# A change to a kernel

A Trainium2 kernel in raw Bass. Each change is traced through the code before it is run; then its result is given, and at the end why.

## The inputs

From the reference program:

~~~python
D_MODEL = 1024
BATCH = 1
SEQ = 2048
DEPTH = 1
D_MIX = D_MODEL
A_HEADS = 4
A_HEAD_DIM = 128
A_WIDTH = A_HEADS * A_HEAD_DIM
CONV_K = 4
CHUNK = 64
B_Q_HEADS = 8
B_KV_HEADS = 2
B_HEAD_DIM = 64
B_GROUP = B_Q_HEADS // B_KV_HEADS
B_WIDTH = B_Q_HEADS * B_HEAD_DIM
B_KV_WIDTH = B_KV_HEADS * B_HEAD_DIM
WINDOW = 128
BLOCK = 128
IN_SIZES = (A_WIDTH, A_WIDTH, A_WIDTH, A_WIDTH, A_HEADS, A_HEADS,
            B_WIDTH, B_KV_WIDTH, B_KV_WIDTH, B_WIDTH)
IN_COLS = sum(IN_SIZES)
DEEPNORM_ALPHA = (2 * DEPTH) ** 0.25
DEEPNORM_BETA = (8 * DEPTH) ** -0.25
LN_EPS = 1e-5
RMS_EPS = 1e-6
L2_EPS = 1e-6
kernel_name = "hybrid_deltanet_swa_sink_alibi_deepnorm"
_drawn_inputs = setup_inputs
def setup_inputs(seed: int = 0) -> dict:
    key = jax.random.key(seed)
    ks = jax.random.split(key, 10)
    x = jax.random.normal(ks[0], (BATCH, SEQ, D_MODEL), jnp.float32)
    col_scale = np.concatenate([
        np.ones(2 * A_WIDTH), np.full(A_WIDTH, DEEPNORM_BETA), np.ones(A_WIDTH + 2 * A_HEADS),
        np.ones(B_WIDTH + B_KV_WIDTH), np.full(B_KV_WIDTH, DEEPNORM_BETA), np.ones(B_WIDTH)]).astype(np.float32)
    w_in = jax.random.normal(ks[1], (DEPTH, D_MODEL, IN_COLS), jnp.float32) * (D_MODEL ** -0.5) * jnp.asarray(col_scale)
    conv_w = jax.random.normal(ks[2], (DEPTH, CONV_K, 3 * A_WIDTH), jnp.float32) * (CONV_K ** -0.5)
    a_log = jnp.log(jax.random.uniform(ks[3], (DEPTH, A_HEADS), jnp.float32, 1.0, 16.0))
    dt = jnp.exp(jax.random.uniform(ks[4], (DEPTH, A_HEADS), jnp.float32, math.log(1e-3), math.log(1e-1)))
    dt_bias = dt + jnp.log(-jnp.expm1(-dt))
    norm_w = 1.0 + 0.02 * jax.random.normal(ks[5], (DEPTH, A_HEAD_DIM), jnp.float32)
    sinks = 0.5 * jax.random.normal(ks[6], (DEPTH, B_Q_HEADS), jnp.float32)
    w_out = jax.random.normal(ks[7], (DEPTH, D_MIX, D_MODEL), jnp.float32) * (D_MIX ** -0.5) * DEEPNORM_BETA
    ln_g = 1.0 + 0.02 * jax.random.normal(ks[8], (DEPTH, D_MODEL), jnp.float32)
    ln_b = 0.02 * jax.random.normal(ks[9], (DEPTH, D_MODEL), jnp.float32)
    return {"x": x, "w_in": w_in, "conv_w": conv_w, "a_log": a_log, "dt_bias": dt_bias,
            "norm_w": norm_w, "sinks": sinks, "w_out": w_out, "ln_g": ln_g, "ln_b": ln_b}
def setup_inputs(seed=0):
    import zlib
    import numpy as np
    out = dict(_drawn_inputs(seed))
    spreads = {}
    factors = {'norm_w': 23.83, 'sinks': 36.698, 'ln_g': 8.98, 'ln_b': 8.558}
    for name, (base, spread) in spreads.items():
        noise = np.random.default_rng([zlib.crc32(name.encode()), seed]).standard_normal(out[name].shape)
        drawn = base * np.exp(spread * noise) if base else spread * noise
        out[name] = __import__('jax').numpy.asarray(drawn.astype(out[name].dtype))
    for name, factor in factors.items():
        out[name] = (out[name] * factor).astype(out[name].dtype)
    return out
~~~

## The kernel

This version passes the check below. Parts that the changes do not touch are left out, as marked.

~~~python
import math
from contextlib import ExitStack
import numpy as np
import concourse.bass as bass
from concourse import mybir
F32 = mybir.dt.float32
F32R = mybir.dt.float32r
U8 = mybir.dt.uint8
ALU = mybir.AluOpType
ACT = mybir.ActivationFunctionType
P = 128
T = 2048
D = 1024
KT = D // P
AH = 4
CONV = 4
UNIT = 512
SBS = T // UNIT
CH = UNIT // P
NT = T // P
LEVELS = 6
PAIRS = 4
BD = 64
ALPHA = 2.0 ** 0.25
LN_EPS, RMS_EPS, L2_EPS = 1e-5, 1e-6, 1e-6
MASKED = -(2.0 ** 100)
EXP_LN_SET = "natural_log_exp_and_others"
N_CONST = 10
LOWEST = -3.0e38
COPY_AT = {4: [[0], [], [1], [2, 3]], 2: [[], [], [0], [1]], 0: [[]] * 4}
SPLIT_PARTS = ((0, 0), (0, 1), (1, 0))
LEVEL_FILL = [[(0, 2), (1, 2)], [(1, 4)], [(1, 4)], [(1, 5)], [(1, 5)], [(1, 4)],
              [(2, 4)], [(2, 4)], [(2, 4)], [(2, 4)], [(2, 4)], []]
RAW_COPY_AT = (0, 2, 5)
START_FILL = (6, 8, 5, 3)
STEP_FILL = [([(2, 4)], [(3, 3)], [(3, 1)])] + [([(3, 2)], [(3, 3)], [(3, 1)])] * (CH - 1)
END_FILL = 2
CONV_AT = [[], [(0, 0), (0, 1)], [(0, 2), (0, 3)], [(1, 0), (1, 1)], [(1, 2), (1, 3)], []]
V_CONV_AT = [(0, 1), (1, 2), (1, 2), (1, 0)]
class Counter:
    def __init__(self, sem, per, start=0):
        self.sem, self.per, self.start = sem, per, start
    def at(self, slot, k):
        h, sb = slot
        return h * (SBS * self.per) + (self.start + sb * self.per + k)
def n_keys(j, s, i):
    return P if s == 0 and i == 0 else 2 * P
def next_slot(slot):
    h, sb = slot
    return (h, sb + 1) if sb < SBS - 1 else (h + 1, 0)
def build_layer(nc, xT, x, w_in, w_ba, conv_w, a_log, dt_bias, norm_w, sinks, w_out, ln_g, ln_b,
                c_tri, c_ident, c_masks, c_dist, c_slope, y_spill, g_rows, out):
    ctx = ExitStack()
    with ctx:
        def sb(name, shape, dt=F32):
            return ctx.enter_context(nc.sbuf_tensor(name, shape, dt))
        def sem(name):
            return ctx.enter_context(nc.semaphore(name))
        def counter(name, per):
            return Counter(sem(name), per)
        from_one = []
        def sem_from_one(name):
            from_one.append(sem(name))
            return from_one[-1]
        def counter_from_one(name, per):
            return Counter(sem_from_one(name), per, start=1)
        bank = [ctx.enter_context(nc.psum_tensor(f"bank{i}", [P, 512], F32)) for i in range(8)]
        dense_bank = bank[0:2]
        half_bank = bank[2:4]
        turn_bank = bank[4:6]
        xr = sb("xr", [P, 2, KT, T], F32R)
        w = sb("w", [P, 4, 2, KT, P], F32R)
        w_raw = sb("w_raw", [P, 2, KT * P])
        ident = sb("ident", [P, P])
        tri = sb("tri", [P, P])
        eps = sb("eps", [P, 2])
        closed = sb("closed", [P, P])
        masks = sb("masks", [P, 1 + LEVELS, P], U8)
        first, levels = masks[:, 0], masks[:, 1:]
        ones = sb("ones", [P, P])
        convw_all = sb("convw_all", [P, AH + 1, 3, CONV])
        convw = sb("convw", [P, 3, CONV])
        normw = sb("normw", [P, 1])
        dtb = sb("dtb", [P, AH])
        alog = sb("alog", [P, AH])
        ba_raw = sb("ba_raw", [P, KT, 2 * AH])
        ba_w = sb("ba_w", [P, 2, KT, 2 * AH], F32R)
        G_, EG, BETA, NBETA, EKD, EGT = range(6)
        cols_all = sb("cols_all", [P, AH, 6, NT])
        cols = sb("cols", [P, 6, NT])
        sums_sq = sb("sums_sq", [P, 2, CH])
        conv_in = sb("conv_in", [P, 3, CONV - 1 + UNIT])
        kq = sb("kq", [P, 2, 2, UNIT])
        v_ch = sb("v_ch", [P, UNIT])
        z_raw = sb("z_raw", [P, UNIT])
        gate = sb("gate", [P, UNIT])
        np_buf = sb("np_buf", [P, 2, CH, P])
        n_buf, p_buf = np_buf[:, 0], np_buf[:, 1]
        work = sb("work", [P, 8, CH, P])
        decay, pt, y_inv, t_inv, k_dec, beta_v, o_tok, o_scaled = (work[:, i] for i in range(8))
        x_stage = [work[:, 2 * i:2 * i + 2].rearrange("p a t n -> p a (t n)") for i in range(4)]
        state = sb("state", [P, P])
        resid = sb("resid", [P, P])
        v_new = sb("v_new", [P, P])
        q_state = sb("q_state", [P, P])
        y_out = sb("y_out", [P, 2, UNIT])
        masks_raw = y_out[:].rearrange("p a n -> p (a n)")[:, 0:(1 + LEVELS) * P]
        pre = gate[:, 0:7 * AH * NT].rearrange("p (a h t) -> p a h t", a=7, h=AH)
        ba_ch = work[0:2 * AH, 4:8].rearrange("p a t n -> p (a t n)")
        g_turned = work[0:AH * NT, 7, 0]
        ea = sb("ea", [P, AH])
        ln_ss = sb("ln_ss", [P, 2, CH])
        r_k = sb("r_k", [P, CH])
        rq2 = sb("rq2", [P, CH])
        col_s = sb("col_s", [P, CH])
        nb_rk = sb("nb_rk", [P, CH])
        w_ks = sb("w_ks", [P, CH])
        kd_s = sb("kd_s", [P, CH])
        ss_o = sb("ss_o", [P, CH])
        rms_in = sb("rms_in", [P, CH])
        rms_ln = sb("rms_ln", [P, CH])
        rms_sum = sb("rms_sum", [P, CH])
        o_scale = sb("o_scale", [P, CH])
        k_ch = work[:, 0:4].rearrange("p a t n -> p (a t n)")
        v_tok = work[:, 4:8].rearrange("p a t n -> p (a t) n")
        q_in = [kq[:, i, 0] for i in range(2)]
        z_in = [kq[:, i, 1] for i in range(2)]
        score = conv_in[:].rearrange("p a n -> p (a n)")[:, 0:4 * 256].rearrange("p (r h n) -> p r h n", r=2, h=2)
        p_turned = [np_buf[:, i] for i in range(2)]
        bias = z_raw[:].rearrange("p (h n) -> p h n", h=2)
        dist = cols_all[:].rearrange("p h c t -> p (h c t)")[:, 0:2 * P]
        SLOPE, SINK, NSINK = range(3)
        pair_all = sb("pair_all", [P, PAIRS, 3, 2])
        pair = sb("pair", [P, 3, 2])
        row_max = sb("row_max", [P, CH, 2])
        neg_max = sb("neg_max", [P, CH, 2])
        row_sum = sb("row_sum", [P, CH, 2])
        sink_in = sb("sink_in", [P, CH, 2])
        sink_exp = sb("sink_exp", [P, CH, 2])
        denom = sb("denom", [P, CH, 2])
        denom_inv = sb("denom_inv", [P, CH, 2])
        wo_rows = [xr[:, :, 2 * (k % 4):2 * (k % 4) + 2, (k // 4) * UNIT:(k // 4 + 1) * UNIT] for k in range(KT)]
        y_split = [xr[:, :, :, D + i * P:D + (i + 1) * P] for i in range(2)]
# ... lines 144 to 175 left out
        prep_ready = counter("prep_ready", 2)
# ... lines 177 to 202 left out
        g_turn_done = sem("g_turn_done")
        g_turned_ready = sem("g_turned_ready")
        g_stored = sem("g_stored")
        g_row_in = counter("g_row_in", 16)
# ... lines 207 to 263 left out
        def halves(buf):
            return [buf[:, 0:2], buf[:, 2:4]]
        def tiles(b, n=CH):
            return b[:, 0:n * P].rearrange("p (t n) -> p t n", n=P)
        def per_tile(col, n=CH):
            return col.unsqueeze(2).to_broadcast([P, n, P])
        def settle(engine):
            engine.sem_inc(passed[engine], 1)
        def dense(c, sbn, steps, place=None):
            place = c if place is None else place
            for s in steps:
                k, part = divmod(s, 3)
                wp, xp = SPLIT_PARTS[part]
                ins = nc.tensor.matmul(dense_bank[c % 2][:], w[:, place, wp, k, :],
                                       xr[:, xp, k, sbn * UNIT:(sbn + 1) * UNIT],
                                       start=(s == 0), stop=(s == 3 * KT - 1))
            return ins
        def count_b(unit, c):
            j, s = unit
            if type(j) is int and j == 0:
                return 64 + 4 * s + c + 1
            return j * 8 + (72 + 2 * s + c + 1)
        def next_tiles(j, s):
            nxt = next_slot((j, s))
            if type(j) is int and j == 0 and s < SBS - 1:
                return nxt, [(0, "k"), (1, "v"), (2, "q"), (3, "z")]
            if type(j) is int and j == PAIRS - 1 and s == SBS - 1:
                return nxt, []
            return nxt, [(0, "q"), (1, "z")]
        def attention_units(engine, program):
            for s in range(SBS):
                program(0, s)
            with engine.Fori(1, PAIRS - 1) as j:
                for s in range(SBS):
                    program(j, s)
            for s in range(SBS):
                program(PAIRS - 1, s)
        block = ctx.enter_context(nc.Block())
        @block.sync
        def _(sp):
            for one in from_one:
                sp.sem_inc(one, 1)
            def load_x(n):
                sbn, k2 = divmod(n, 4)
                if n >= 4:
                    sp.wait_ge(x_split, n - 3)
                sp.dma_start(x_stage[n % 4],
                             xT[2 * k2 * P:(2 * k2 + 2) * P, sbn * UNIT:(sbn + 1) * UNIT]
                             .rearrange("(k p) t -> p k t", p=P)).then_inc(x_in[n % 4], 16)
            def load_w(c, tile):
                sp.dma_start(w_raw[:, c % 2], tile).then_inc(w_landed[c % 2], 16)
# ... lines 315 to 323 left out
            for n in range(4, 16):
                load_x(n)
            sp.wait_ge(g_turned_ready, 1)
            sp.dma_start(g_rows[0:AH * NT], g_turned).then_inc(g_stored, 16)
            sp.dma_start(g_rows[AH * NT:(AH + 1) * NT], g_turned[0:NT]).then_inc(g_stored, 16)
            with sp.Fori(0, AH) as h:
                def load_next_w(c):
                    sp.wait_ge(w_ready, h * 4 + (4 + c - 1))
                    settle(sp)
                    load_w(c, w_in[bass.ds(h * 4 + (4 + c), 1)].rearrange("a p n -> (a p) n"))
                def store_y(s):
                    sp.wait_ge(y_out_ready.sem, y_out_ready.at((h, s), 1))
                    settle(sp)
                    sp.dma_start(y_spill[bass.ds(h, 1), :, s * UNIT:(s + 1) * UNIT].rearrange("a p n -> (a p) n"),
                                 y_out[:, s % 2]).then_inc(y_spilled[s % 2], 16)
# ... lines 339 to 348 left out
            def attention_unit(j, s):
                if s == 0 and not (type(j) is int and j == PAIRS - 1):
                    for c in range(2):
                        sp.wait_ge(w_ready, j * 2 + (19 + c))
                        settle(sp)
                        load_w(c, w_in[bass.ds(j * 2 + (20 + c), 1)].rearrange("a p n -> (a p) n"))
                if type(j) is int and j == PAIRS - 1:
                    for k in ((0, 1), (2, 3, 4, 5), (6, 7), ())[s]:
                        load_wo(k)
# ... lines 358 to 366 left out
            def load_wo(k):
                if k < 2:
                    sp.wait_ge(w_ready, 25 + k)
                else:
                    sp.wait_ge(wo_split, k - 1)
                sp.dma_start(w_raw[:, k % 2], w_out[k]).then_inc(w_landed[k % 2], 16)
            y_tiles = y_spill.rearrange("c p (t n) -> t p c n", n=P)
            def load_y_tile(t, i):
                sp.dma_start(y_tile[i], y_tiles[bass.ds(t, 1)].rearrange("a p c n -> (a p) c n")).then_inc(y_in[i], 16)
            def load_x_tile(t, i):
                sp.dma_start(x_tile[i], x[bass.ds(t * P, P)]).then_inc(xt_in[i], 16)
# ... lines 378 to 384 left out
            def store_tile(t2, i):
                t = t2 * 2 + i
                sp.wait_ge(shifted, t + 1)
                settle(sp)
                sp.dma_start(out[bass.ds(t * P, P)], res[i]).then_inc(out_sent[i], 16)
            with sp.Fori(0, NT // 2 - 1) as t2:
                for i in range(2):
                    sp.wait_ge(y_low, t2 * 2 + (i + 1))
                    settle(sp)
                    load_y_tile(t2 * 2 + (2 + i), i)
                for i in range(2):
                    sp.wait_ge(res_ready, t2 * 4 + (2 * i + 2))
                    settle(sp)
                    load_x_tile(t2 * 2 + (2 + i), i)
                for i in range(2):
                    store_tile(t2, i)
            for i in range(2):
                store_tile(NT // 2 - 1, i)
            for i in range(2):
                sp.wait_ge(out_sent[i], 16 * NT // 2 + 1)
        @block.gpsimd
        def _(pool):
            def split(c, landed, count):
                hi = w[:, c, 0].rearrange("p k n -> p (k n)")
                lo = w[:, c, 1].rearrange("p k n -> p (k n)")
                pool.wait_ge(w_landed[c % 2], landed)
                settle(pool)
                nc.gpsimd.tensor_scalar(hi, w_raw[:, c % 2], 1.0, None, ALU.mult).then_inc(w_high, 1)
                pool.wait_ge(w_high, count)
                nc.gpsimd.tensor_tensor(lo, w_raw[:, c % 2], hi, ALU.subtract).then_inc(w_ready, 1)
            for n in range(4):
                split(n, 16 * (n // 2 + 1), n + 1)
            pool.wait_ge(const_in, 16 * N_CONST)
            pool.wait_ge(x_split, 16)
            with pool.Fori(0, AH) as h:
                def clear_t(s):
                    pool.wait_ge(y_ready.sem, y_ready.at((h, s), 0))
                    settle(pool)
                    nc.gpsimd.tensor_copy(t_inv, ident[:].unsqueeze(1).to_broadcast([P, CH, P]))\
                        .then_inc(t_cleared.sem, 1)
                def split_next(c):
                    pool.wait_ge(dense_done.sem, dense_done.at((h, 3), c + 1))
                    split(c, h * 32 + 16 * (2 + c // 2 + 1), h * 4 + (4 + c + 1))
                clear_t(0)
                clear_t(1)
                clear_t(2)
                split_next(0)
                split_next(1)
                split_next(2)
                clear_t(3)
                split_next(3)
            for c in range(2):
                pool.wait_ge(dense_done.sem, count_b((0, SBS - 1), c))
                split(c, 16 * 11, 21 + c)
            with pool.Fori(1, PAIRS - 1) as j:
                for c in range(2):
                    pool.wait_ge(dense_done.sem, count_b((j, SBS - 1), c))
                    split(c, j * 16 + 16 * 11, j * 2 + (21 + c))
            for k in range(KT):
                pool.wait_ge(w_landed[k % 2], 16 * (14 + k // 2))
                pool.wait_ge(dense_done.sem, count_b((PAIRS - 1, k // 4), 1))
                raw = w_raw[:, k % 2].rearrange("p (a n) -> p a n", a=2)
                nc.gpsimd.tensor_scalar(wo_rows[k][:, 0], raw, 1.0, None, ALU.mult).then_inc(wo_high, 1)
                pool.wait_ge(wo_high, k + 1)
                nc.gpsimd.tensor_tensor(wo_rows[k][:, 1], raw, wo_rows[k][:, 0], ALU.subtract).then_inc(wo_split, 1)
            pool.wait_ge(gb_in, 32)
            with pool.Fori(0, NT // 2) as t2:
                for i in range(2):
                    pool.wait_ge(normed, t2 * 2 + (i + 1))
                    nc.gpsimd.tensor_tensor(res[i], res[i], gain, ALU.mult).then_inc(scaled, 1)
                    pool.wait_ge(scaled, t2 * 2 + (i + 1))
                    nc.gpsimd.tensor_tensor(res[i], res[i], shift, ALU.add).then_inc(shifted, 1)
        @block.tensor
        def _(pe):
            def project_first(c):
                pe.wait_ge(w_ready, c + 1)
                if c >= 2:
                    pe.wait_ge(raw_copied.sem, c - 1)
                for k2 in range(4):
                    pe.wait_ge(x_split, k2 + 1)
                    ins = dense(c, 0, range(6 * k2, 6 * k2 + 6))
                ins.then_inc(dense_done.sem, 1)
            project_first(0)
            project_first(1)
            pe.wait_ge(const_ready, 4)
            for sbn in range(SBS):
                pe.wait_ge(x_split, 4 * (sbn + 1))
                for n in range(24):
                    k, part = divmod(n, 3)
                    wp, xp = SPLIT_PARTS[part]
                    last = nc.tensor.matmul(bank[2 + sbn][0:2 * AH], ba_w[:, wp, k, :],
                                            xr[:, xp, k, sbn * UNIT:(sbn + 1) * UNIT], start=(n == 0), stop=(n == 23))
                last.then_inc(ba_projected, 1)
            project_first(2)
            for i in range(NT):
                pe.wait_ge(ba_copied, i // CH + 1)
                last = nc.tensor.transpose(bank[6][:, i * 8:(i + 1) * 8], ba_ch[:, i * P:(i + 1) * P],
                                           ident[0:2 * AH, 0:2 * AH])
            last.then_inc(ba_done, 1)
            project_first(3)
            pe.wait_ge(g_ready, 1)
            g_cols = pre[:, 5].rearrange("p h t -> p (h t)")
            nc.tensor.matmul(bank[3][:, 0:AH * NT], tri[:], g_cols, start=True, stop=True).then_inc(g_sums, 1)
            nc.tensor.matmul(bank[4][:, 0:AH * NT], ones[:], g_cols, start=True, stop=True).then_inc(g_sums, 1)
            pe.wait_ge(g_copied, 1)
            nc.tensor.transpose(bank[5][0:AH * NT, 0:P], pre[:, 2].rearrange("p h t -> p (h t)"), ident[:])\
                .then_inc(g_turn_done, 1)
            def turn_o(unit):
                pe.wait_ge(o_scaled_ready.sem, o_scaled_ready.at(unit, 1))
                for i in range(CH):
                    ins = nc.tensor.transpose(bank[6][:, i * P:(i + 1) * P], o_scaled[:, i], ident[:])
                ins.then_inc(ot_done.sem, 1)
            def slot_program(h, s):
                me = (h, s)
                nxt = next_slot(me)
                sbn = (s + 1) % SBS
                par = s % 2
                done = [0, 0, 0, 0]
                def fill(c, n):
                    a = done[c]
                    if a == 0:
                        if sbn == 0:
                            pe.wait_ge(w_ready, h * 4 + (4 + c + 1))
                        if c >= 2:
                            pe.wait_ge(raw_copied.sem, raw_copied.at(nxt, c - 1))
                        else:
                            pe.wait_ge(raw_copied.sem, raw_copied.at(me, c + 3))
                    ins = dense(c, sbn, range(a, a + n))
                    done[c] = a + n
                    if done[c] == 24:
                        ins.then_inc(dense_done.sem, 1)
                pe.wait_ge(prep_ready.sem, prep_ready.at(me, 1))
                if s > 0:
                    pe.wait_ge(o_ready.sem, o_ready.at(me, 0))
                    pe.wait_ge(state_ready.sem, state_ready.at(me, 0))
                for i in range(CH):
                    ins = nc.tensor.transpose(bank[5][:, i * P:(i + 1) * P], kq[:, par, 0, i * P:(i + 1) * P], ident[:])
                ins.then_inc(ktok_done.sem, 1)
                for i in range(CH):
                    ins = nc.tensor.transpose(bank[7][:, i * P:(i + 1) * P], kq[:, par, 1, i * P:(i + 1) * P], ident[:])
                ins.then_inc(qtok_done.sem, 1)
                for hf in range(2):
                    for i in range(2):
                        t = 2 * hf + i
                        ins = nc.tensor.matmul(half_bank[hf][:, i * 256:(i + 1) * 256],
                                               kq[:, par, 0, t * P:(t + 1) * P], kq[:, par, :, t * P:(t + 1) * P],
                                               start=True, stop=True)
                    ins.then_inc(kk_done.sem, 1)
                    if hf == 0 and s > 0:
                        turn_o((h, s - 1))
                fill(0, START_FILL[0])
                pe.wait_ge(prep_ready.sem, prep_ready.at(me, 2))
                pe.wait_ge(y_out_ready.sem, y_out_ready.at(me, 0))
                for i in range(CH):
                    ins = nc.tensor.transpose(bank[6][:, i * P:(i + 1) * P], v_ch[:, i * P:(i + 1) * P], ident[:])
                ins.then_inc(vtok_done.sem, 1)
                fill(0, START_FILL[1])
                for hf in range(2):
                    pe.wait_ge(zp_ready.sem, zp_ready.at(me, 2 * hf + 2))
                    for i in range(2):
                        ins = nc.tensor.transpose(half_bank[hf][:, i * P:(i + 1) * P], p_buf[:, 2 * hf + i], ident[:])
                    ins.then_inc(zt_done.sem, 1)
                fill(0, START_FILL[2])
                for hf in range(2):
                    pe.wait_ge(t1_ready.sem, t1_ready.at(me, hf + 1))
                    for i in range(2):
                        ins = nc.tensor.transpose(half_bank[hf][:, i * P:(i + 1) * P], t_inv[:, 2 * hf + i], ident[:])
                    ins.then_inc(y1_done.sem, 1)
                fill(0, START_FILL[3])
                for l in range(LEVELS):
                    for hf in range(2):
                        if l == 0:
                            pe.wait_ge(y1_copied.sem, y1_copied.at(me, hf + 1))
                        else:
                            pe.wait_ge(y_ready.sem, y_ready.at(me, 2 * (l - 1) + hf + 1))
                        for i in range(2):
                            t = 2 * hf + i
                            ins = nc.tensor.matmul(half_bank[hf][:, i * P:(i + 1) * P], n_buf[:, t], y_inv[:, t],
                                                   start=True, stop=True)
                        ins.then_inc(p_done.sem, 1)
                        if l > 0:
                            if l == 1:
                                pe.wait_ge(k_dec_ready.sem, k_dec_ready.at(me, 1))
                            for i in range(2):
                                ins = nc.tensor.transpose(turn_bank[hf][:, i * P:(i + 1) * P],
                                                          y_inv[:, 2 * hf + i], ident[:])
                            ins.then_inc(turn_done.sem, 1)
                    for c, n in LEVEL_FILL[2 * l]:
                        fill(c, n)
                    for hf in range(2):
                        pe.wait_ge(p_copied.sem, p_copied.at(me, 2 * l + hf + 1))
                        if l > 0:
                            pe.wait_ge(t_copied.sem, t_copied.at(me, 2 * (l - 1) + hf + 1))
                        for i in range(2):
                            t = 2 * hf + i
                            ins = nc.tensor.matmul(half_bank[hf][:, i * P:(i + 1) * P], t_inv[:, t], p_buf[:, t],
                                                   start=True, stop=True)
                        ins.then_inc(yy_done.sem, 1)
                    for c, n in LEVEL_FILL[2 * l + 1]:
                        fill(c, n)
                for i in range(CH):
                    if i == 0:
                        pe.wait_ge(beta_v_ready.sem, beta_v_ready.at(me, 1))
                        if s == 0:
                            pe.wait_ge(state_zeroed, h + 1)
                    pe.wait_ge(state_ready.sem, state_ready.at(me, i))
                    nc.tensor.matmul(bank[5][:, 0:P], kq[:, par, 0, i * P:(i + 1) * P], state[:],
                                     start=True, stop=True).then_inc(ks_done.sem, 1)
                    nc.tensor.matmul(bank[6][:, 0:P], kq[:, par, 1, i * P:(i + 1) * P], state[:],
                                     start=True, stop=True).then_inc(qs_done.sem, 1)
                    for c, n in STEP_FILL[i][0]:
                        fill(c, n)
                    if i == 0:
                        pe.wait_ge(y_ready.sem, y_ready.at(me, 2 * LEVELS))
                    pe.wait_ge(resid_ready.sem, resid_ready.at(me, i + 1))
                    nc.tensor.matmul(bank[5][:, 0:P], y_inv[:, i], resid[:], start=True, stop=True)\
                        .then_inc(tr_done.sem, 1)
                    for c, n in STEP_FILL[i][1]:
                        fill(c, n)
                    pe.wait_ge(v_new_ready.sem, v_new_ready.at(me, i + 1))
                    nc.tensor.matmul(bank[5][:, 0:P], k_dec[:, i], v_new[:], start=True, stop=True)\
                        .then_inc(kv_done.sem, 1)
                    nc.tensor.matmul(bank[7][:, 0:P], pt[:, i], v_new[:], start=True, stop=True)\
                        .then_inc(o_done.sem, 1)
                    for c, n in STEP_FILL[i][2]:
                        fill(c, n)
                fill(3, END_FILL)
                assert done == [24] * 4, done
                if s == SBS - 1:
                    turn_o(me)
            with pe.Fori(0, AH) as h:
                for s in range(SBS):
                    slot_program(h, s)
            def attention_unit(j, s):
                me = (j, s)
                nxt, kinds = next_tiles(j, s)
                todo = 24 * len(kinds)
                sbn = (s + 1) % SBS
                done = [0]
                def fill(n):
                    for _ in range(min(n, todo - done[0])):
                        c, step = divmod(done[0], 24)
                        if step == 0:
                            if sbn == 0:
                                pe.wait_ge(w_ready, j * 2 + (21 + c))
                            pe.wait_ge(raw_copied.sem, count_b(nxt, c) - 2)
                        ins = dense(c, sbn, [step], place=kinds[c][0])
                        done[0] += 1
                        if step == 23:
                            ins.then_inc(dense_done.sem, 1)
                first = type(j) is int and j == 0 and s == 0
                def scores(i):
                    qt = s * CH + i
                    k0 = max(qt - 1, 0) * P
                    n = (qt + 1) * P - k0
                    for hd in range(2):
                        rows = slice(hd * BD, (hd + 1) * BD)
                        if i >= 2:
                            pe.wait_ge(max_ready.sem, max_ready.at(me, 2 * (i - 2) + hd + 1))
                        nc.tensor.matmul(bank[2 + 2 * (i % 2) + hd][:, 0:n], q_in[s % 2][rows, i * P:(i + 1) * P],
                                         k_ch[rows, k0:k0 + n], start=True, stop=True).then_inc(score_done.sem, 1)
                def turn(i):
                    pe.wait_ge(p_scaled.sem, p_scaled.at(me, 2 * i + 2))
                    if i > 0:
                        pe.wait_ge(p_turned_ready.sem, p_turned_ready.at(me, i))
                    for hd in range(2):
                        for kb in range(1 if (s, i) == (0, 0) else 2):
                            q = 2 * hd + kb
                            ins = nc.tensor.transpose(bank[6][:, q * P:(q + 1) * P],
                                                      score[:, i % 2, hd, kb * P:(kb + 1) * P], ident[:])
                    ins.then_inc(p_turn_done.sem, 1)
                def values(i):
                    qt = s * CH + i
                    kbs = [0] if qt == 0 else [0, 1]
                    pe.wait_ge(p_turned_ready.sem, p_turned_ready.at(me, i + 1))
                    for hd in range(2):
                        for kb in kbs:
                            ins = nc.tensor.matmul(bank[7][hd * BD:(hd + 1) * BD, i * P:(i + 1) * P],
                                                   v_tok[:, max(qt - 1, 0) + kb, hd * BD:(hd + 1) * BD],
                                                   p_turned[i % 2][:, 2 * hd + kb],
                                                   start=(kb == kbs[0]), stop=(kb == kbs[-1]))
                    ins.then_inc(pv_done.sem, 1)
                if type(j) is int and j == 0 and s == 0:
                    pe.wait_ge(moved, 4)
                else:
                    pe.wait_ge(raw_copied.sem, count_b(me, 2 if (type(j) is int and j == 0) else 0))
                if not first:
                    pe.wait_ge(max_ready.sem, max_ready.at(me, 0))
                    pe.wait_ge(p_turned_ready.sem, p_turned_ready.at(me, 0))
                if type(j) is int and j == 0:
                    for i in range(CH):
                        ins = nc.tensor.transpose(bank[6][:, i * P:(i + 1) * P], v_ch[:, i * P:(i + 1) * P], ident[:])
                    ins.then_inc(vt_done.sem, 1)
                scores(0)
                scores(1)
                f = todo // 24 * 3
                fill(2 * f)
                if type(j) is int and j == 0:
                    pe.wait_ge(vt_copied.sem, s + 1)
                turn(0)
                scores(2)
                fill(f)
                if not first:
                    pe.wait_ge(y_b_ready.sem, y_b_ready.at(me, 0))
                values(0)
                turn(1)
                scores(3)
                fill(f)
                values(1)
                turn(2)
                fill(f)
                values(2)
                turn(3)
                fill(f)
                values(3)
                fill(96)
            attention_units(pe, attention_unit)
            pe.wait_ge(wo_split, KT)
            def project_tiles(t2, first):
                for i in range(2):
                    pe.wait_ge(y_low, t2 * 2 + (i + 1))
                    for half in range(2):
                        if not first:
                            pe.wait_ge(res_ready, t2 * 4 + (2 * i + half - 3))
                        for n in range(3 * KT):
                            k, part = divmod(n, 3)
                            wp, yp = SPLIT_PARTS[part]
                            ins = nc.tensor.matmul(bank[2 * i + half][:], y_split[i][:, yp, k],
                                                   wo_rows[k][:, wp, half],
                                                   start=(n == 0), stop=(n == 3 * KT - 1))
                        ins.then_inc(proj_done, 1)
            project_tiles(0, True)
            with pe.Fori(1, NT // 2) as t2:
                project_tiles(t2, False)
        @block.scalar
        def _(act):
            for dst, src in ((ident[:], c_ident), (tri[:], c_tri), (ba_raw[:], w_ba), (masks_raw, c_masks),
                             (convw_all[:, 0:AH], conv_w), (normw[:], norm_w),
                             (dtb[:], dt_bias), (alog[:], a_log),
                             (pair_all[:, :, SLOPE], c_slope), (pair_all[:, :, SINK], sinks)):
                act.dma_start(dst, src).then_inc(const_in, 16)
            act.preload_act_table_set(EXP_LN_SET)
            def x_high_part(n):
                sbn, k2 = divmod(n, 4)
                act.wait_ge(x_in[n % 4], 16 * (n // 4 + 1))
                nc.scalar.activation(xr[:, 0, 2 * k2:2 * k2 + 2, sbn * UNIT:(sbn + 1) * UNIT], x_stage[n % 4], ACT.Copy)\
                    .then_inc(x_high, 1)
            def copy_raw(unit, c):
                act.wait_ge(dense_done.sem, dense_done.at(unit, c + 1))
                dst = conv_in[:, c, CONV - 1:] if c < 3 else z_raw[:]
                nc.scalar.activation(dst, dense_bank[c % 2][:], ACT.Copy).then_inc(raw_copied.sem, 1)
            for n in range(8):
                x_high_part(n)
            copy_raw((0, 0), 0)
            for n in range(8, 10):
                x_high_part(n)
            copy_raw((0, 0), 1)
            for n in range(10, 16):
                x_high_part(n)
            copy_raw((0, 0), 2)
            act.wait_ge(const_in, 16 * N_CONST)
            nc.scalar.activation(ea[:], alog[:], ACT.Exp).then_inc(pre_act, 1)
            act.wait_ge(pre_dve, 4)
            nc.scalar.activation(pre[:, 2], pre[:, 1], ACT.Exp, scale=-1.0).then_inc(pre_act, 1)
            nc.scalar.activation(pre[:, 3], pre[:, 6], ACT.Exp, scale=-1.0).then_inc(pre_act, 1)
            act.wait_ge(pre_act, 2)
            nc.scalar.activation(pre[:, 4], pre[:, 2], ACT.Ln, bias=1.0).then_inc(pre_act, 1)
            copy_raw((0, 0), 3)
            act.wait_ge(g_diff, 2)
            nc.scalar.activation(cols_all[:, :, EG], cols_all[:, :, G_], ACT.Exp).then_inc(pre_act, 1)
            nc.scalar.activation(cols_all[:, :, EKD], pre[:, 4], ACT.Exp).then_inc(pre_act, 1)
            nc.scalar.activation(cols_all[:, :, EGT], bank[4][:, 0:AH * NT].rearrange("p (h t) -> p h t", h=AH),
                                 ACT.Exp).then_inc(pre_act, 1)
            def prepare(unit, s):
                kq_s = kq[:, s % 2].rearrange("p a n -> p (a n)")
                act.wait_ge(conv_ready.sem, conv_ready.at(unit, 2))
                nc.scalar.activation(kq_s, kq_s, ACT.Silu).then_inc(prep_ready.sem, 1)
                act.wait_ge(conv_ready.sem, conv_ready.at(unit, 3))
                nc.scalar.activation(v_ch[:], v_ch[:], ACT.Silu).then_inc(prep_ready.sem, 1)
            def load_g_row(unit, row):
                rows = g_rows[bass.ds(row, CH)].rearrange("t n -> (t n)")
                act.dma_start(decay.rearrange("p t n -> p (t n)"), rows.partition_broadcast(P)).then_inc(g_row_in.sem, 16)
            act.wait_ge(g_stored, 32)
            load_g_row((0, 0), 0)
            prepare((0, 0), 0)
            def slot_program(h, s):
                me = (h, s)
                nxt = next_slot(me)
                if s == 0:
                    act.preload_act_table_set(EXP_LN_SET)
                def squares(a, turned, src, dst):
                    act.wait_ge(turned.sem, turned.at(me, 1))
                    for i in range(CH):
                        nc.scalar.activation(dst[:, i], src[:, i * P:(i + 1) * P], ACT.Square,
                                             accum_out=sums_sq[:, a, i:i + 1]).then_inc(kq_ss_ready.sem, 1)
                squares(0, ktok_done, bank[5], n_buf)
                act.wait_ge(kq_ss_ready.sem, kq_ss_ready.at(me, CH))
                nc.scalar.activation(ln_ss[:, 0], sums_sq[:, 0], ACT.Ln, bias=eps[:, 0:1]).then_inc(ln_ready.sem, 1)
                act.wait_ge(ln_ready.sem, ln_ready.at(me, 1))
                nc.scalar.activation(r_k[:], ln_ss[:, 0], ACT.Exp, scale=-0.5).then_inc(rk_ready.sem, 1)
                squares(1, qtok_done, bank[7], p_buf)
                act.wait_ge(gdiff_ready.sem, gdiff_ready.at(me, CH))
                nc.scalar.activation(decay, decay, ACT.Exp).then_inc(decay_ready.sem, 1)
                act.wait_ge(kq_ss_ready.sem, kq_ss_ready.at(me, 2 * CH))
                nc.scalar.activation(ln_ss[:, 1], sums_sq[:, 1], ACT.Ln, bias=eps[:, 0:1]).then_inc(ln_ready.sem, 1)
                act.wait_ge(ln_ready.sem, ln_ready.at(me, 2))
                nc.scalar.activation(rq2[:], ln_ss[:, 1], ACT.Exp, scale=-1.0).then_inc(rk_ready.sem, 1)
                for hf in range(2):
                    act.wait_ge(y1_done.sem, y1_done.at(me, hf + 1))
                    nc.scalar.activation(halves(y_inv)[hf], tiles(half_bank[hf], 2), ACT.Copy)\
                        .then_inc(y1_copied.sem, 1)
                act.wait_ge(zp_ready.sem, zp_ready.at(me, 4))
                load_g_row(nxt, h * NT + (s + 1) * CH)
                for l in range(LEVELS):
                    for hf in range(2):
                        act.wait_ge(p_done.sem, p_done.at(me, 2 * l + hf + 1))
                        nc.scalar.activation(halves(p_buf)[hf], tiles(half_bank[hf], 2), ACT.Copy)\
                            .then_inc(p_copied.sem, 1)
                        if l > 0:
                            act.wait_ge(turn_done.sem, turn_done.at(me, 2 * (l - 1) + hf + 1))
                            nc.scalar.activation(halves(t_inv)[hf], tiles(turn_bank[hf], 2), ACT.Copy)\
                                .then_inc(t_copied.sem, 1)
                    if l in RAW_COPY_AT:
                        c = RAW_COPY_AT.index(l)
                        act.wait_ge(tail_saved.sem, tail_saved.at(me, c + 1))
                        copy_raw(nxt, c)
                act.wait_ge(y_out_ready.sem, y_out_ready.at(me, 0))
                act.wait_ge(raw_copied.sem, raw_copied.at(me, 4))
                nc.scalar.activation(gate[:], z_raw[:], ACT.Silu).then_inc(gate_ready.sem, 1)
                act.wait_ge(y_ready.sem, y_ready.at(me, 2 * LEVELS))
                prepare(nxt, s + 1)
                act.preload_act_table_set(EXP_LN_SET)
                act.wait_ge(small.sem, small.at(me, 5))
                nc.scalar.activation(rms_ln[:], rms_in[:], ACT.Ln, bias=eps[:, 0:1]).then_inc(rms_ln_ready.sem, 1)
                act.wait_ge(small.sem, small.at(me, 6))
                nc.scalar.activation(o_scale[:], rms_sum[:], ACT.Exp, scale=-0.5).then_inc(o_scale_ready.sem, 1)
                copy_raw(nxt, 3)
            with act.Fori(0, AH) as h:
                for s in range(SBS):
                    slot_program(h, s)
            act.wait_ge(y_out_ready.sem, y_out_ready.at((AH, 0), 0))
            act.wait_ge(prep_ready.sem, prep_ready.at((AH, 0), 2))
            act.wait_ge(raw_copied.sem, raw_copied.at((AH, 0), 4))
            act.wait_ge(g_row_in.sem, g_row_in.at((AH, 0), 16))
            act.wait_ge(tail_saved.sem, 3 * (SBS * AH + 1))
            nc.scalar.activation(k_ch[:, 0:UNIT], conv_in[:, 0, CONV - 1:], ACT.Copy).then_inc(moved, 1)
            nc.scalar.activation(v_ch[:], conv_in[:, 1, CONV - 1:], ACT.Copy).then_inc(moved, 1)
            nc.scalar.activation(q_in[0], conv_in[:, 2, CONV - 1:], ACT.Copy).then_inc(moved, 1)
            nc.scalar.activation(z_in[0], z_raw[:], ACT.Copy).then_inc(moved, 1)
            def attention_unit(j, s):
                me = (j, s)
                nxt, kinds = next_tiles(j, s)
                sn = (s + 1) % SBS
                def copy_next(c):
                    act.wait_ge(dense_done.sem, count_b(nxt, c))
                    kind = kinds[c][1]
                    if kind == "v":
                        act.wait_ge(vt_done.sem, s + 1)
                    dst = {"k": k_ch[:, sn * UNIT:(sn + 1) * UNIT], "v": v_ch[:], "q": q_in[sn % 2], "z": z_in[sn % 2]}[kind]
                    nc.scalar.activation(dst, dense_bank[c % 2][:], ACT.Copy).then_inc(raw_copied.sem, 1)
                for i in range(CH):
                    keys = slice(0, n_keys(j, s, i))
                    act.wait_ge(nmax_ready.sem, nmax_ready.at(me, i + 1))
                    for hd in range(2):
                        sc = score[:, i % 2, hd, keys]
                        nc.scalar.activation(sc, sc, ACT.Exp, bias=neg_max[:, i, hd:hd + 1],
                                             accum_out=row_sum[:, i, hd:hd + 1]).then_inc(exp_ready.sem, 1)
                    act.wait_ge(sink_in_ready.sem, sink_in_ready.at(me, i + 1))
                    nc.scalar.activation(sink_exp[:, i], sink_in[:, i], ACT.Exp).then_inc(sink_exp_ready.sem, 1)
                    if i == CH - 1:
                        if type(j) is int and j == 0 and s == 0:
                            act.wait_ge(moved, 4)
                        else:
                            act.wait_ge(raw_copied.sem, count_b(me, 3 if (type(j) is int and j == 0) else 1))
                            act.wait_ge(y_b_ready.sem, y_b_ready.at(me, 0))
                        nc.scalar.activation(gate[:], z_in[s % 2], ACT.Silu).then_inc(gate_b_ready.sem, 1)
                        act.preload_act_table_set(EXP_LN_SET)
                    for c in COPY_AT[len(kinds)][i]:
                        copy_next(c)
            attention_units(act, attention_unit)
            def high(t2, i):
                act.wait_ge(y_in[i], t2 * 16 + 16)
                nc.scalar.activation(y_split[i][:, 0], y_tile[i], ACT.Copy).then_inc(y_high, 1)
            def inverse_deviation(t2, i):
                act.wait_ge(moments_ready, t2 * 2 + (i + 1))
                nc.scalar.activation(ln_var[:], moments[:, 1:2], ACT.Ln, bias=eps[:, 1:2]).then_inc(var_ready, 1)
                act.wait_ge(var_ready, t2 * 2 + (i + 1))
                nc.scalar.activation(rstd[:], ln_var[:], ACT.Exp, scale=-0.5).then_inc(rstd_ready, 1)
            high(0, 0)
            high(0, 1)
# ... lines 875 to 883 left out
        def _(dve):
            def x_low_part(n):
                sbn, k2 = divmod(n, 4)
                at = (slice(2 * k2, 2 * k2 + 2), slice(sbn * UNIT, (sbn + 1) * UNIT))
                dve.wait_ge(x_high, n + 1)
                nc.vector.tensor_tensor(xr[:, 1, at[0], at[1]], x_stage[n % 4], xr[:, 0, at[0], at[1]], ALU.subtract)\
                    .then_inc(x_split, 1)
# ... lines 891 to 930 left out
            def conv_v(unit, s, piece):
                step, half = divmod(piece, 2)
                conv(unit, s, 2, step, (half * UNIT // 2, (half + 1) * UNIT // 2), piece)
# ... lines 934 to 972 left out
            dve.wait_ge(g_turn_done, 1)
            nc.vector.tensor_copy(g_turned, bank[5][0:AH * NT, 0:P]).then_inc(g_turned_ready, 1)
            dve.wait_ge(masks_ready, 1)
            dve.wait_ge(pre_act, 7)
            dve.wait_ge(pre_dve, 8)
            def gated(unit, s):
                h = unit[0]
                dve.wait_ge(ot_done.sem, ot_done.at(unit, 1))
                dve.wait_ge(gate_ready.sem, gate_ready.at(unit, 1))
                dve.wait_ge(y_spilled[s % 2], h * 32 + (16 * (s // 2) + 1))
                nc.vector.scalar_tensor_tensor(y_out[:, s % 2], bank[6][:], normw[:], gate[:], ALU.mult, ALU.mult)\
                    .then_inc(y_out_ready.sem, 1)
# ... lines 985 to 988 left out
                def next_conv(c, step):
                    conv(nxt, (s + 1) % SBS, c, step)
                v_pieces = iter(range(2 * CONV))
                def next_v_pieces(n):
                    for _ in range(n):
                        conv_v(nxt, (s + 1) % SBS, next(v_pieces))
# ... lines 995 to 1090 left out
            def attention_unit(j, s):
                me = (j, s)
                if s == 0:
# ... lines 1094 to 1099 left out
                    dve.wait_ge(bias_ready, j * 2 + 2)
                if type(j) is int and j == 0:
                    dve.wait_ge(vt_done.sem, s + 1)
                    nc.vector.tensor_copy(v_tok[:, s * CH:(s + 1) * CH], tiles(bank[6])).then_inc(vt_copied.sem, 1)
# ... lines 1104 to 1120 left out
                def normalise_scores(i):
                    n = n_keys(j, s, i)
                    dve.wait_ge(exp_ready.sem, exp_ready.at(me, 2 * i + 2))
                    dve.wait_ge(sink_exp_ready.sem, sink_exp_ready.at(me, i + 1))
                    nc.vector.tensor_tensor(denom[:, i], row_sum[:, i], sink_exp[:, i], ALU.add).then_inc(denom_step.sem, 1)
                    dve.wait_ge(denom_step.sem, denom_step.at(me, 2 * i + 1))
                    nc.vector.reciprocal(denom_inv[:, i], denom[:, i]).then_inc(denom_step.sem, 1)
                    dve.wait_ge(denom_step.sem, denom_step.at(me, 2 * i + 2))
                    for hd in range(2):
                        p = score[:, i % 2, hd, 0:n]
                        nc.vector.tensor_scalar(p, p, denom_inv[:, i, hd:hd + 1], None, ALU.mult).then_inc(p_scaled.sem, 1)
                def copy_turned(i):
                    blocks = 1 if n_keys(j, s, i) == P else 2
                    view = lambda a: a.rearrange("p (h k) n -> p h k n", k=2)[:, :, 0:blocks]
                    dve.wait_ge(p_turn_done.sem, p_turn_done.at(me, i + 1))
                    if i >= 2:
                        dve.wait_ge(pv_done.sem, pv_done.at(me, i - 1))
                    nc.vector.tensor_copy(view(p_turned[i % 2]), view(tiles(bank[6]))).then_inc(p_turned_ready.sem, 1)
# ... lines 1139 to 1157 left out
            def low(t2, i):
                dve.wait_ge(y_high, t2 * 2 + (i + 1))
                nc.vector.tensor_tensor(y_split[i][:, 1], y_tile[i], y_split[i][:, 0], ALU.subtract).then_inc(y_low, 1)
# ... lines 1161 to 1185 left out
ORDER = ["xT", "x", "w_in", "w_ba", "conv_w", "a_log", "dt_bias", "norm_w", "sinks", "w_out", "ln_g", "ln_b",
# ... lines 1187 to 1227 left out
def kernel(**inputs):
# ... lines 1229 to 1232 left out
    args = [nc.dram_tensor(n, arrays[n].shape, mybir.dt.from_np(arrays[n].dtype), kind="ExternalInput").ap()
            for n in ORDER]
    y_spill = nc.dram_tensor("y_spill", (KT, P, T), F32, kind="Internal").ap()
    out = nc.dram_tensor("out", (T, D), F32, kind="ExternalOutput").ap()
    g_rows = nc.dram_tensor("g_rows", ((AH + 1) * NT, P), F32, kind="Internal").ap()
# ... lines 1238 to 1241 left out
~~~

## The check

Each version is built for the chip and then run in the instruction-level simulator with its race detector on. The run must end, and the outputs must be finite and agree with the reference within bounds. A version can fail by a data race, a semaphore race, a deadlock, NaN or inf, wrong values, a read of memory that it has not written, or a refusal by the build. The simulator fills memory that was never written with NaN and refuses most reads of bytes that still belong to an earlier tile. The race detector takes semaphore waits and drains, with what follows from them, as order. Queue order serves between TensorE's matmuls and transposes, except in the row-tile case below; on another engine it does not order a compute instruction's write after an earlier compute instruction's read, whatever the distance. It also counts as data races, when nothing orders them, two engines on one PSUM bank and 32-partition quadrant, reads included; two matmuls from different row tiles of one tiling mode into one bank and quadrant; and two Pool instructions in which different Q7 cores both read or both write the same 16 partitions, the cores being counted from each operand's start partition. A wait on an engine's compute instruction covers its earlier compute instructions. Most reads of SBUF or PSUM bytes last written under another tensor's name are refused, padding included.

## Change 1, to the kernel above

~~~diff
--- before.py
+++ after.py
@@ -35,6 +35,7 @@
 START_FILL = (6, 8, 5, 3)
 STEP_FILL = [([(2, 4)], [(3, 3)], [(3, 1)])] + [([(3, 2)], [(3, 3)], [(3, 1)])] * (CH - 1)
 END_FILL = 2
+TURN_O_AFTER = 1
 CONV_AT = [[], [(0, 0), (0, 1)], [(0, 2), (0, 3)], [(1, 0), (1, 1)], [(1, 2), (1, 3)], []]
 V_CONV_AT = [(0, 1), (1, 2), (1, 2), (1, 0)]
 class Counter:
@@ -489,6 +490,7 @@
             pe.wait_ge(g_copied, 1)
             nc.tensor.transpose(bank[5][0:AH * NT, 0:P], pre[:, 2].rearrange("p h t -> p (h t)"), ident[:])\
                 .then_inc(g_turn_done, 1)
+            pe.wait_ge(g_turned_ready, 1)
             def turn_o(unit):
                 pe.wait_ge(o_scaled_ready.sem, o_scaled_ready.at(unit, 1))
                 for i in range(CH):
@@ -530,7 +532,7 @@
                                                kq[:, par, 0, t * P:(t + 1) * P], kq[:, par, :, t * P:(t + 1) * P],
                                                start=True, stop=True)
                     ins.then_inc(kk_done.sem, 1)
-                    if hf == 0 and s > 0:
+                    if hf == TURN_O_AFTER and s > 0:
                         turn_o((h, s - 1))
                 fill(0, START_FILL[0])
                 pe.wait_ge(prep_ready.sem, prep_ready.at(me, 2))
@@ -764,9 +766,9 @@
             def load_g_row(unit, row):
                 rows = g_rows[bass.ds(row, CH)].rearrange("t n -> (t n)")
                 act.dma_start(decay.rearrange("p t n -> p (t n)"), rows.partition_broadcast(P)).then_inc(g_row_in.sem, 16)
+            prepare((0, 0), 0)
             act.wait_ge(g_stored, 32)
             load_g_row((0, 0), 0)
-            prepare((0, 0), 0)
             def slot_program(h, s):
                 me = (h, s)
                 nxt = next_slot(me)
~~~

### Trace

1. Hunks, in order.
 - `TURN_O_AFTER = 1`: a new constant.
 - `pe.wait_ge(g_turned_ready, 1)` is added on TensorE after the transpose into `bank[5]` and before the head loop; it touches one semaphore.
 - `if hf == TURN_O_AFTER and s > 0`: the transposes of the previous slot's `o_scaled` into `bank[6]` move from after the first half of the key products (`bank[2]`) to after the second (`bank[3]`).
 - On ScalarE `prepare((0, 0), 0)` moves ahead of `act.wait_ge(g_stored, 32)` and `load_g_row((0, 0), 0)`; it touches `kq[:, 0]`, `v_ch` and `prep_ready`.

2. What order did the old place of `prepare` supply? The chain ran: VectorE `tensor_copy(g_turned, bank[5]...)` → `g_turned_ready` → sync queue's two stores → `g_stored` 32 → ScalarE → `prep_ready` → TensorE `pe.wait_ge(prep_ready.sem, prep_ready.at(me, 1))` → transposes into `bank[5]`. With `prepare` first, `prep_ready` no longer implies that the copy out of `bank[5]` has finished. Slot (0,0) would then write `bank[5]` against VectorE's read, the same-bank collision that the Trainium skill's PSUM page describes. The added `pe.wait_ge(g_turned_ready, 1)` stands before `slot_program(0, 0)` and names the copy's own increment, so that order is restored directly.

3. Can the new TensorE wait hang? The copy waits for `g_turn_done`, incremented by the transpose just above the new wait. VectorE's lines 934 to 972 are left out, but the old chain already needed the copy before the first slot could start on TensorE, so nothing ahead of the copy can need slot work. `g_turned_ready` goes 0 to 1 once; sync and TensorE both wait for 1, and no clear is printed. No cycle.

4. Other PSUM banks in slot (0,0).
 - `bank[7]` has no earlier use in the printed lines.
 - `bank[2]` to `bank[5]` held the ba projections; `ba_copied` is waited to 15 // 4 + 1 = 4.
 - `bank[3]` then held the g sums. Any VectorE read of them ahead of the copy is covered by the new wait, since a wait covers that engine's earlier instructions; the reading lines themselves are left out.
 - `bank[4]` is read by ScalarE's `EGT` exponential, before `prepare` on that queue, so `prep_ready` covers it. Its next write is at level 1.

5. Does the early Silu touch live bytes? `kq` and `v_ch` are separate tensors, not parts of `work` or `gate`. The waits `conv_ready` 2 and 3 stay inside `prepare`, so the values exist. The `pre` view lies in `gate`, which `prepare` does not write. Slot (0,0) preloads the exp/ln set at `s == 0` before its Ln and Exp. This closes.

6. `g_turned` is `work[0:64, 7, 0]`, inside `o_scaled`, and two stores read it. Could VectorE overwrite it before they land? ScalarE still waits `g_stored` 32 before any slot instruction. `decay` for slot (0,0) comes from a ScalarE Exp after that wait, and the slot's output needs it, so the write follows the stores. The VectorE line is left out; the printed dependence is `decay_ready`.

7. The row load into `decay` still follows `g_stored` 32, so DRAM `g_rows` is complete when read. `g_row_in` receives the same 16 in the same sequence. `decay` shares bytes with `x_stage[0]`, whose last VectorE read precedes the copy that starts the store chain.

8. The moved `turn_o`, slot (h,1). Old order: products hf 0, `o_scaled_ready` for (h,0), transposes, products hf 1. Now hf 1 writes `bank[3]` without that wait. Who last used `bank[3]`? Level 5, hf 1 of slot (h,0): its result is read under `y_ready`, and TensorE waited `y_ready.at(me, 2 * LEVELS)`, count 12, in that slot's first step. ScalarE's copies of `bank[3]` precede the `yy` matmuls through `p_copied`. Free.

9. Does anything need `ot_done` before the second `kk_done`? The second products have no wait of their own, so `kk_done` only comes sooner, and `ot_done` needs only `o_scaled_ready`, as before. `gated` waits `ot_done` itself before reading `bank[6]`. The later `v_ch` transposes into `bank[6]` keep `y_out_ready.at(me, 0)`. Slots (h,2) and (h,3) repeat this; s = 0 skips it; the closing `turn_o(me)` at s = 3 is unchanged. One `ot_done` increment per slot remains.

10. Weighing: no fault was found. The riskiest new access is the first slot's write of `bank[5]` after the earlier `prep_ready`; `pe.wait_ge(g_turned_ready, 1)` closes it. What remains uncertain lies in left-out VectorE lines. The forecast is a pass.

Verdict before the run: it passes the check (chance of passing: 90 in 100).

### Result

The version passed the check.

## Why change 1 passed

A near version failed with a data race:

~~~text
PsumBankConflict: PSUM bank conflict (core 0): PE WRITE(bank5) and the earlier DVE READ(bank5) both use PSUM bank 5, partitions 0-31, and nothing orders them: the earlier instruction is DVE instruction #63 and engine PE is only synchronized with DVE instructions through #62.
Prior Instruction I-5369 : DVE TensorCopy wait:S[g_turn_done]>=1 out=[dt.float32@work_set+3584:[[4096, 64], [1, 128]]] in=[dt.float32@bank5_set:[[512, 64], [1, 128]]]  update:S[g_turned_ready]++1
[cut]
~~~

From that version to this one:

~~~diff
--- before.py
+++ after.py
@@ -491,4 +491,5 @@
             nc.tensor.transpose(bank[5][0:AH * NT, 0:P], pre[:, 2].rearrange("p h t -> p (h t)"), ident[:])\
                 .then_inc(g_turn_done, 1)
+            pe.wait_ge(g_turned_ready, 1)
             def turn_o(unit):
                 pe.wait_ge(o_scaled_ready.sem, o_scaled_ready.at(unit, 1))
~~~

The weak point is slot (0,0)'s first write of `bank[5]`. VectorE's `tensor_copy(g_turned, bank[5][0:AH * NT, 0:P])` reads that bank. TensorE then transposes `kq` into it after `pe.wait_ge(prep_ready.sem, prep_ready.at(me, 1))`. Before the change, ScalarE ran `prepare((0, 0), 0)` only after `act.wait_ge(g_stored, 32)`. The stores behind `g_stored` wait for `g_turned_ready`, so `prep_ready` implied that the copy had finished.

The change puts `prepare` first and cuts that chain. `pe.wait_ge(g_turned_ready, 1)` replaces it: TensorE waits for the copy's own increment before the head loop.

The near version lacks only that line. Its message names a PE write of bank 5 against DVE instruction #63, a TensorCopy that waits on `g_turn_done` and updates `g_turned_ready`; PE was synchronized with DVE only through #62. The PE instruction is not printed; likely it is slot (0,0)'s first transpose into `bank[5]`.

The deciding rule is the check's: two engines on one PSUM bank and 32-partition quadrant with no order between them fail. The Trainium skill's PSUM page describes the same collision as a hardware error on trn2. A chip run of either version is not run.

The move of `turn_o` adds no conflict: `y_ready.at(me, 2 * LEVELS)` of the earlier slot already freed `bank[3]`.

The trace in hindsight. The forecast was right. Step 2 decided it: it found the cut chain through `g_stored` and the wait that replaces it, and the near version's message names the same copy out of bank 5. Steps 3, 4, 6 and 7 rested partly on left-out VectorE lines: what precedes the copy, the reads of `bank[3]`, the write of `o_scaled` and the last read of `x_stage[0]`. The passing run settles these for the simulator and its race detector, and settles that the added wait closes no cycle. The message also shows that PE had order with DVE through #62 without the new line, so of the VectorE instructions up to #63 the wait had only the copy left to cover.

To carry over. When an instruction is moved ahead of a wait, list what its semaphore used to imply through that wait, including the release of a PSUM bank by another engine, and check that the next user of the bank still waits for that release, directly or through another chain of waits.
